# A change to a kernel

A Trainium2 kernel in Tile. Each change is traced through the code before it is run; then its result is given, and at the end why.

## The inputs

From the reference program:

~~~python
D_MODEL = 1024
BATCH = 1
SEQ = 512
DEPTH = 2
GRID_W = 64
CTX_LEN = 256
N_MIXERS = 3
N_A_LAYERS = (DEPTH + 2) // N_MIXERS
N_B_LAYERS = (DEPTH + 1) // N_MIXERS
N_C_LAYERS = DEPTH // N_MIXERS
BLOCK = 128
WINDOW = 128
BAND = BLOCK + 2 * WINDOW
A_HEAD_DIM = 64
A_HEADS = D_MODEL // A_HEAD_DIM
A_KV_HEADS = A_HEADS // 4
A_GROUP = A_HEADS // A_KV_HEADS
A_Q_DIM = A_HEADS * A_HEAD_DIM
A_KV_DIM = A_KV_HEADS * A_HEAD_DIM
A_QKV_DIM = A_Q_DIM + 2 * A_KV_DIM
CHUNK = 128
B_WIDTH = D_MODEL
B_GROUPS = 8
B_GROUP_W = B_WIDTH // B_GROUPS
C_HEAD_DIM = 128
C_HEADS = D_MODEL // C_HEAD_DIM
C_KV_HEADS = C_HEADS // 2
C_GROUP = C_HEADS // C_KV_HEADS
C_Q_DIM = C_HEADS * C_HEAD_DIM
C_KV_DIM = C_KV_HEADS * C_HEAD_DIM
C_QKV_DIM = C_Q_DIM + 2 * C_KV_DIM
FFN_HIDDEN = int(math.ceil(8 * D_MODEL / 3 / 256)) * 256
ROPE_THETA = 10000.0
RMS_EPS = 1e-6
LN_EPS = 1e-5
NEG_INF = -1e30
kernel_name = 'hybrid_interleaved_dit_prefix_ctx'
_drawn_inputs = setup_inputs
def setup_inputs(seed: int = 0) -> dict:
    key = jax.random.key(seed)
    ks = jax.random.split(key, 24)
    def nrm(k, shape, scale):
        return jax.random.normal(k, shape, jnp.float32) * scale
    d = D_MODEL
    return {
        'x': nrm(ks[0], (BATCH, SEQ, d), 1.0),
        'c': nrm(ks[1], (BATCH, d), 1.0),
        'ctx': nrm(ks[2], (BATCH, CTX_LEN, d), 1.0),
        'c_ctx': nrm(ks[3], (d,), 1.0),
        'ada_w': nrm(ks[4], (DEPTH, d, 6 * d), 0.5 * d ** -0.5),
        'ada_b': nrm(ks[5], (DEPTH, 6 * d), 0.01),
        'norm_g': 1.0 + nrm(ks[6], (DEPTH, 4, d), 0.01),
        'ffn_w_in': nrm(ks[7], (DEPTH, d, 2 * FFN_HIDDEN), d ** -0.5),
        'ffn_w_out': nrm(ks[8], (DEPTH, FFN_HIDDEN, d), FFN_HIDDEN ** -0.5),
        'a_w_qkv': nrm(ks[9], (N_A_LAYERS, d, A_QKV_DIM), d ** -0.5),
        'a_w_o': nrm(ks[10], (N_A_LAYERS, A_Q_DIM, d), A_Q_DIM ** -0.5),
        'a_sink': nrm(ks[11], (N_A_LAYERS, A_HEADS), 0.5),
        'b_w_in': nrm(ks[12], (N_B_LAYERS, d, 2 * B_WIDTH), d ** -0.5),
        'b_b_in': nrm(ks[13], (N_B_LAYERS, 2 * B_WIDTH), 0.01),
        'b_ln_g': 1.0 + nrm(ks[14], (N_B_LAYERS, B_WIDTH), 0.01),
        'b_ln_b': nrm(ks[15], (N_B_LAYERS, B_WIDTH), 0.01),
        'b_w_s': nrm(ks[16], (N_B_LAYERS, B_GROUPS, CHUNK, CHUNK), CHUNK ** -0.5),
        'b_b_s': 1.0 + nrm(ks[17], (N_B_LAYERS, B_GROUPS, CHUNK), 0.02),
        'b_w_o': nrm(ks[18], (N_B_LAYERS, B_WIDTH, d), B_WIDTH ** -0.5),
        'c_w_qkv': nrm(ks[19], (N_C_LAYERS, d, C_QKV_DIM), d ** -0.5),
        'c_w_o': nrm(ks[20], (N_C_LAYERS, C_Q_DIM, d), C_Q_DIM ** -0.5),
        'c_q_g': 1.0 + nrm(ks[21], (N_C_LAYERS, C_HEAD_DIM), 0.01),
        'c_k_g': 1.0 + nrm(ks[22], (N_C_LAYERS, C_HEAD_DIM), 0.01),
    }
def setup_inputs(seed=0):
    import zlib
    import numpy as np
    out = dict(_drawn_inputs(seed))
    spreads = {}
    factors = {'norm_g': 6.111,
     'a_sink': 8.0,
     'b_b_in': 44.381,
     'b_ln_g': 64.0,
     'b_ln_b': 64.0,
     'b_b_s': 55.801}
    for name, (base, spread) in spreads.items():
        noise = np.random.default_rng([zlib.crc32(name.encode()), seed]).standard_normal(out[name].shape)
        drawn = base * np.exp(spread * noise) if base else spread * noise
        out[name] = jnp.asarray(drawn.astype(out[name].dtype))
    for name, factor in factors.items():
        out[name] = (out[name] * factor).astype(out[name].dtype)
    return out
~~~

## The kernel

This version passes the check below. Parts that the changes do not touch are left out, as marked.

~~~python
from contextlib import ExitStack
import concourse.bass as bass
import concourse.tile as tile
from concourse import mybir
from concourse._compat import with_exitstack
F32 = mybir.dt.float32
F32R = mybir.dt.float32r
BF16 = mybir.dt.bfloat16
AF = mybir.ActivationFunctionType
ALU = mybir.AluOpType
AX = mybir.AxisListType
P = 128
D = 1024
KC = D // P
SEQ = 512
NT = SEQ // P
CTX = 256
NCT = CTX // P
HEADS = 16
KVH = 4
GRP = HEADS // KVH
HD = 64
FF = 2816
NFF = FF // P
G8 = 8
RMS_EPS = 1e-6
LN_EPS = 1e-5
NEG = -1e30
NKEY = SEQ + CTX
@with_exitstack
def backbone_kernel(ctx: ExitStack, tc: tile.TileContext, a, out):
    nc = tc.nc
    PSUM = bass.MemoryType.PSUM
    def pool(name, bufs=1, **kw):
        return tc.tile_pool(name=name, bufs=bufs, reuse_waits="tile", **kw)
    base = ctx.enter_context(pool("base"))
    def dma(dst, src):
        nc.sync.dma_start(out=dst, in_=src)
    def split(hi, lo, src):
        nc.scalar.copy(out=hi, in_=src)
        nc.vector.tensor_tensor(out=lo, in0=src, in1=hi.bitcast(F32), op=ALU.subtract)
    def small(k, name):
        return base.tile([P, k], F32, name=name, tag="small", bufs=12)
    mhalf = base.tile([P, 1], F32, name="mhalf")
    nc.vector.memset(mhalf, -0.5)
    def rstd_of(ms, eps, name):
        r = small(1, name)
        nc.vector.tensor_scalar(out=r, in0=ms, scalar1=eps, scalar2=None, op0=ALU.add)
        nc.gpsimd.tensor_tensor(out=r, in0=r, in1=mhalf, op=ALU.pow)
        return r
    def mean_square(src, name, bias=None):
        ms = small(1, name)
        junk = base.tile([P, D], BF16, name="junk", tag="junk", bufs=1)
        nc.scalar.activation(out=junk, in_=src, func=AF.Square, scale=1.0 / 32.0, accum_out=ms,
                             **({} if bias is None else {"bias": bias}))
        return ms
    def vec(name, cols=D):
        return base.tile([P, cols], F32, name=name, tag="vec", bufs=6)
# ... lines 59 to 65 stand in the diff
        def __init__(self, srcs):
            self.srcs, self.raws, self.parts = srcs, {}, {}
            self.n_raw = self.n_split = 0
        def _fetch(self, upto):
            while self.n_raw < min(upto, len(self.srcs)):
                t = raw("w_raw")
                dma(t, self.srcs[self.n_raw])
                self.raws[self.n_raw] = t
                self.n_raw += 1
        def ahead(self, i, n=2):
            while self.n_split < min(i + n, len(self.srcs)):
                u = self.n_split
                self._fetch(u + 1)
                t, got = self.raws.pop(u), []
                for h in range(2):
                    hi = base.tile([P, D], F32R, name="w_hi", tag="w_hi", bufs=4)
                    lo = base.tile([P, D], F32R, name="w_lo", tag="w_lo", bufs=4)
                    split(hi, lo, t[:, h * D:(h + 1) * D])
                    got.append((hi, lo))
                self.parts[u] = got
                self.n_split += 1
            if n == 2:
                self._fetch(i + 3)
        def get(self, i, n=2):
# ... lines 90 to 101 stand in the diff
    dma(ident, a["ident"])
    cols = base.tile([P, 3 * KC], F32, name="cols")
# ... lines 104 to 110 stand in the diff
    ones32 = small(1, "ones32")
    nc.vector.memset(ones32, 1.0)
    nc.scalar.copy(out=ones, in_=ones32.to_broadcast([P, P]))
    nsink = base.tile([P, HEADS], F32, name="nsink")
# ... lines 115 to 176 stand in the diff
                return
    attn = pool("attn")
    attn_p = attn.__enter__()
# ... lines 180 to 189 stand in the diff
    psA_p = psA.__enter__()
    def slotA(name):
# ... lines 192 to 392 stand in the diff
            nc.vector.tensor_tensor_reduce(out=s, in0=s, in1=msk, scale=1.0, scalar=-3.0e38,
# ... lines 394 to 400 stand in the diff
        nc.vector.tensor_tensor(out=st[:, 0:4], in0=st[:, 4:8], in1=sinks[:, g * GRP:(g + 1) * GRP], op=ALU.add)
        nc.scalar.activation(out=st[:, 12:16], in_=st[:, 0:4], func=AF.Exp)
        nc.vector.tensor_tensor(out=st[:, 8:12], in0=st[:, 8:12], in1=st[:, 12:16], op=ALU.add)
        nc.vector.reciprocal(out=st[:, 12:16], in_=st[:, 8:12])
        for j in range(GRP):
            nc.gpsimd.tensor_scalar(out=probs[j][:, 0:n], in0=probs[j][:, 0:n], scalar1=st[:, 12 + j:13 + j],
                                    scalar2=1.0, op0=ALU.mult, op1=ALU.mult)
        return kt, probs
    def values(t, g, kt, probs):
# ... lines 410 to 416 stand in the diff
            hi, lo = pt[:, 0:512], pt[:, 512:1024]
            split(hi, lo, ps)
# ... lines 419 to 447 stand in the diff
    def chain(t, ps, G, nxt):
        r = rstd_of(mean_square(ps, "msy"), RMS_EPS, "ry")
        tmp = big("tmp")
        nc.vector.scalar_tensor_tensor(out=tmp[:, 0:D], in0=ps, scalar=r, in1=G, op0=ALU.mult, op1=ALU.mult)
        nc.vector.tensor_tensor(out=x[:, t, :], in0=x[:, t, :], in1=tmp[:, 0:D], op=ALU.add)
        if nxt is None:
            dma(out[t], x[:, t, :])
            return
        S, B, H = nxt
# ... lines 457 to 491 stand in the diff
        return st
    def new_h():
        return hb.tile([P, 2 * KC, SEQ], F32R, name="H", tag="H", bufs=1)
    def ffn(layer, H, nxt_of, bg=None):
        with pool(f"ffn{layer}") as fp:
            act = fp.tile([P, NFF, SEQ], F32, name="act")
            def unit(ps, parts, c0, c1):
                for z in range(2):
                    dst = ps[:, z * 512 + c0:z * 512 + c1]
                    for k in range(KC):
                        hi, lo = (p[:, (k % 4) * 256 + z * P:(k % 4) * 256 + (z + 1) * P] for p in parts[k // 4])
# ... lines 503 to 511 left out
            for c in range(0, SEQ, 256):
                for n in range(2):
                    unit(p0[n], w0[n], c, c + 256)
            for n in range(2):
                gated(n, p0[n])
            for n in range(2, NFF):
                ps = slot("f")
# ... lines 519 to 543 stand in the diff
    rows = [vec("brow0")] + [gp.tile([P, D], F32, name=f"row{i}", tag="rows", bufs=2) for i in range(2)]
    for i in range(3):
        dma(rows[i], a["brow"][i].partition_broadcast(P))
    bs = vec("bs")
    dma(bs, a["bs"].partition_broadcast(P))
    bu = base.tile([P, KC], F32, name="bu")
    dma(bu, a["bu"])
    wraw = raw("ws_raw")
    dma(wraw[:, 0:D], a["ws"])
    whi = gp.tile([P, D], F32R, name="ws_hi")
    wlo = gp.tile([P, D], F32R, name="ws_lo")
# ... lines 555 to 558 left out
    parts = [ws.get(GM0), ws.get(GM0 + 1)]
# ... lines 560 to 564 left out
    parts = [ws.get(GM0 + 2), ws.get(GM0 + 3)]
    for t in range(NT):
# ... lines 567 to 570 left out
        tmp = big("vtmp")
        v, w = tmp[:, 0:D], tmp[:, D:]
        nc.vector.tensor_tensor(out=v, in0=v_ps[t], in1=rows[0], op=ALU.add)
        s = small(1, "vsum")
        nc.scalar.activation(out=w, in_=v, func=AF.Gelu, accum_out=s)
        mu = small(2, "mu")
        nc.vector.tensor_scalar(out=mu[:, 0:1], in0=s, scalar1=1.0 / D, scalar2=None, op0=ALU.mult)
        nc.vector.tensor_scalar(out=mu[:, 1:2], in0=s, scalar1=-1.0 / D / 32.0, scalar2=None, op0=ALU.mult)
        r = rstd_of(mean_square(w, "var", bias=mu[:, 1:2]), LN_EPS, "rv")
        nc.vector.tensor_scalar(out=v, in0=w, scalar1=mu[:, 0:1], scalar2=r, op0=ALU.subtract, op1=ALU.mult)
# ... lines 581 to 587 stand in the diff
        for n in range(NT):
            dst = ps[:, n * P:(n + 1) * P]
            c = slice(g * P, (g + 1) * P)
# ... lines 591 to 597 stand in the diff
        nc.vector.tensor_tensor(out=uT, in0=uT, in1=m, op=ALU.mult)
    uTs = {}
    for u in range(4):
        parts = ws.get(GM0 + 4 + u)
        ps = slot("u")
        for z in range(2):
            g = 2 * u + z
            dst = ps[:, z * 512:(z + 1) * 512]
            for k in range(KC):
                hi, lo = (p[:, (k % 4) * 256 + z * P:(k % 4) * 256 + (z + 1) * P] for p in parts[k // 4])
                nc.tensor.matmul(dst, hi, H[:, k, :], start=k == 0, stop=False)
                nc.tensor.matmul(dst, hi, H[:, KC + k, :], start=False, stop=False)
                nc.tensor.matmul(dst, lo, H[:, k, :], start=False, stop=k == KC - 1)
            uT = gp.tile([P, SEQ], F32, name="uT", tag="uT", bufs=8)
            nc.scalar.activation(out=uT, in_=dst, func=AF.Gelu, bias=bu[:, g:g + 1])
            uTs[g] = uT
# ... lines 614 to 628 stand in the diff
    cont = np.ascontiguousarray
    def rows(w):
        return w.reshape(-1, 2, P, D).transpose(0, 2, 1, 3).reshape(-1, P, 2 * D)
    def pair_cols(wa, wb):
        n = wa.shape[1] // P
        s = np.stack([wa.reshape(KC, P, n, P), wb.reshape(KC, P, n, P)], axis=3)
        return s.transpose(2, 1, 0, 3, 4).reshape(n, P, 2 * D)
# ... lines 636 to 652 stand in the diff
    o["cols"] = cont(np.concatenate([col(g["ada_b"][0, :D]), col(g["ada_b"][0, D:2 * D]), col(g["norm_g"][0, 0])], axis=1))
    o["cc"] = cont(np.concatenate([col(g["c"][0]), col(g["c_ctx"])], axis=1))
    o["x"] = cont(g["x"].reshape(NT, P, D))
    o["ctx"] = cont(g["ctx"].reshape(NCT, P, D))
    o["norm_g"] = cont(g["norm_g"])
    o["sink"] = cont(g["a_sink"][0])
    o["brow"] = cont(np.stack([g["b_b_in"][0, D:], g["b_ln_g"][0], g["b_ln_b"][0]]))
# ... lines 660 to 664 left out
    prev = np.where(i[None, :] >= i[:, None], 0.0, NEG).astype(np.float32)
    nxt = np.where(i[None, :] <= i[:, None], 0.0, NEG).astype(np.float32)
# ... lines 667 to 672 left out
    cos = np.cos(ang.astype(np.float64)).astype(np.float32)
    sin = np.sin(ang.astype(np.float64)).astype(np.float32)
# ... lines 675 to 688 left out
~~~

## The check

Each version is built for the chip and then run in the instruction-level simulator with its race detector on. The run must end, and the outputs must be finite and agree with the reference within bounds. A version can fail by a data race, a semaphore race, a deadlock, NaN or inf, wrong values, a read of memory that it has not written, or a refusal by the build. The simulator fills memory that was never written with NaN and refuses most reads of bytes that still belong to an earlier tile. Tile gives a tile its slot at its first write; tiles of one tag take their slots in the order in which the code first writes them, while other ready work may be reordered; a deadlock over slots is found when the kernel is built. The race detector takes semaphore waits and drains, with what follows from them, as order. Queue order serves between TensorE's matmuls and transposes, except in the row-tile case below; on another engine it does not order a compute instruction's write after an earlier compute instruction's read, whatever the distance. It also counts as data races, when nothing orders them, two engines on one PSUM bank and 32-partition quadrant, reads included; two matmuls from different row tiles of one tiling mode into one bank and quadrant; and two Pool instructions in which different Q7 cores both read or both write the same 16 partitions, the cores being counted from each operand's start partition. A wait on an engine's compute instruction covers its earlier compute instructions. Most reads of SBUF or PSUM bytes last written under another tensor's name are refused, padding included.

## Change 1, to the kernel above

~~~diff
--- before.py
+++ after.py
@@ -59,7 +59,7 @@
     def big(name):
         return base.tile([P, 2 * D], F32, name=name, tag="big", bufs=2)
     def stage(name):
-        return base.tile([P, D], F32R, name=name, tag="stg", bufs=3)
+        return base.tile([P, D], F32R, name=name, tag="stg", bufs=4)
     def raw(name):
         return base.tile([P, 2 * D], F32, name=name, tag="raw", bufs=2)
     class Stream:
@@ -90,12 +90,28 @@
             self.ahead(i, n)
             return self.parts[i]
     W = a["w"]
+    W = a["w"]
+    QKV0, NQ = 0, 6
     QKV0, NQ = 0, 6
     WO0 = NQ
+    WO0 = NQ
+    F1 = [WO0 + 4, WO0 + 4 + 33 + 12]
     F1 = [WO0 + 4, WO0 + 4 + 33 + 12]
     F2 = [F1[0] + 22, F1[1] + 22]
+    F2 = [F1[0] + 22, F1[1] + 22]
+    GM0 = F2[0] + 11
     GM0 = F2[0] + 11
     ws = Stream([W[u] for u in range(F2[1] + 11)])
+    ws = Stream([W[u] for u in range(F2[1] + 11)])
+    def mm3(dst, lh, ll, rh, rl, first, last):
+        nc.tensor.matmul(dst, lh, rh, start=first, stop=False)
+        nc.tensor.matmul(dst, lh, rl, start=False, stop=False)
+        nc.tensor.matmul(dst, ll, rh, start=False, stop=last)
+    def mm_a(ps, lh, ll, whi, wlo, first, last):
+        for i, (l, w) in enumerate(((lh, whi), (lh, wlo), (ll, whi))):
+            for n in range(2):
+                nc.tensor.matmul(ps[:, n * 512:(n + 1) * 512], l, w[:, n * 512:(n + 1) * 512],
+                                 start=first and i == 0, stop=last and i == 2)
     cc = base.tile([P, 2 * KC], F32, name="cc")
     dma(cc, a["cc"])
     ident = base.tile([P, P], F32, name="ident")
@@ -104,7 +120,6 @@
     dma(cols, a["cols"])
     sinks = base.tile([P, HEADS], F32, name="sinks")
     dma(sinks, a["sink"].partition_broadcast(P))
-    x = base.tile([P, NT, D], F32, name="x")
     sc = base.tile([P, 2 * KC], F32, name="sc")
     nc.scalar.activation(out=sc, in_=cc, func=AF.Silu)
     ones = base.tile([P, P], F32R, name="ones")
@@ -115,62 +130,51 @@
     nc.vector.tensor_scalar(out=nsink, in0=sinks, scalar1=-1.0, scalar2=None, op0=ALU.mult)
     sc1 = base.tile([P, KC], F32, name="sc1")
     nc.vector.tensor_scalar(out=sc1, in0=cols[:, KC:2 * KC], scalar1=1.0, scalar2=None, op0=ALU.add)
-    def ada_pair(layer, pair, psp, tag, finish):
-        acc = [vec("acc0"), vec("acc1")]
-        for h in range(2):
-            nc.gpsimd.memset(acc[h], 0.0)
-            dma(acc[h][0:1, :], a["ada_b"][layer, pair][:, h * D:(h + 1) * D])
-        yield
-        for k in range(KC):
-            t = raw("ada_raw")
-            dma(t, a["ada"][layer, pair, k])
-            for h in range(2):
-                nc.vector.scalar_tensor_tensor(out=acc[h], in0=t[:, h * D:(h + 1) * D], scalar=sc[:, k:k + 1],
-                                               in1=acc[h], op0=ALU.mult, op1=ALU.add)
-            yield
-        for h in range(2):
-            hi, lo = stage("acc_hi"), stage("acc_lo")
-            split(hi, lo, acc[h])
-            ps = psp.tile([P, D], F32, name="ada_ps", tag=tag)
-            for part in (hi, lo):
-                for n in range(2):
-                    nc.tensor.matmul(ps[:, n * 512:(n + 1) * 512], ones, part[:, n * 512:(n + 1) * 512],
-                                     start=part is hi, stop=part is lo)
-            finish(h, ps)
-            yield
-    def norm_row(layer, j):
-        t = vec("norm_row")
+    V = {}
+    def norm_row(layer, j, name):
+        t = vec(name)
         dma(t, a["norm_g"][layer, j].partition_broadcast(P))
         return t
-    def shift_vec(ps, name):
-        t = vec(name)
-        nc.scalar.copy(out=t, in_=ps)
-        return t
-    def scale_vec(ps, layer, j, name):
-        g = norm_row(layer, j)
-        nc.vector.scalar_tensor_tensor(out=g, in0=ps, scalar=1.0, in1=g, op0=ALU.add, op1=ALU.mult)
-        return g
-    def gate_vec(ps, layer, j, name):
-        g = norm_row(layer, j)
-        nc.vector.tensor_tensor(out=g, in0=ps, in1=g, op=ALU.mult)
-        return g
-    V = {}
-    def ada_finish(layer, pair):
-        def f(h, ps):
-            s = 2 * pair + h
-            if s == 0:
-                V[layer, "Bm"] = shift_vec(ps, "Bm")
-            elif s == 1:
-                V[layer, "Sm"] = scale_vec(ps, layer, 0, "Sm")
-            elif s == 2:
-                V[layer, "Gm"] = gate_vec(ps, layer, 1, "Gm")
-            elif s == 3:
-                V[layer, "Bf"] = shift_vec(ps, "Bf")
-            elif s == 4:
-                V[layer, "Sf"] = scale_vec(ps, layer, 2, "Sf")
+    def ada_section(layer, s, bank, on_pool=False):
+        acc = vec("acc")
+        nc.gpsimd.memset(acc, 0.0)
+        dma(acc[0:1, :], a["ada_b"][layer, s])
+        yield
+        for u in range(KC // 2):
+            t = raw("ada_raw")
+            dma(t, a["ada"][layer, s, u])
+            for h in range(2):
+                w, f = t[:, h * D:(h + 1) * D], sc[:, 2 * u + h:2 * u + h + 1]
+                if on_pool:
+                    for c in range(0, D, 512):
+                        wc, ac = w[:, c:c + 512], acc[:, c:c + 512]
+                        nc.gpsimd.tensor_scalar(out=wc, in0=wc, scalar1=f, scalar2=1.0, op0=ALU.mult, op1=ALU.mult)
+                        nc.gpsimd.tensor_tensor(out=ac, in0=ac, in1=wc, op=ALU.add)
+                else:
+                    nc.vector.scalar_tensor_tensor(out=acc, in0=w, scalar=f, in1=acc, op0=ALU.mult, op1=ALU.add)
+                yield
+        hi, lo = stage("acc_hi"), stage("acc_lo")
+        split(hi, lo, acc)
+        if s in (0, 3):
+            row = vec("shift")
+        else:
+            row = norm_row(layer, {1: 0, 2: 1, 4: 2, 5: 3}[s], "gain")
+        for c in range(0, D, 512):
+            ps = bank("ada_ps")[:, 0:512]
+            nc.tensor.matmul(ps, ones, hi[:, c:c + 512], start=True, stop=False)
+            nc.tensor.matmul(ps, ones, lo[:, c:c + 512], start=False, stop=True)
+            r = row[:, c:c + 512]
+            if s in (0, 3):
+                nc.scalar.copy(out=r, in_=ps)
+            elif s in (1, 4):
+                nc.vector.scalar_tensor_tensor(out=r, in0=ps, scalar=1.0, in1=r, op0=ALU.add, op1=ALU.mult)
             else:
-                V[layer, "Gf"] = gate_vec(ps, layer, 3, "Gf")
-        return f
+                nc.vector.tensor_tensor(out=r, in0=ps, in1=r, op=ALU.mult)
+            yield
+        V[layer, s] = row
+    def ada(layer, sections, bank, on_pool=()):
+        for s in sections:
+            yield from ada_section(layer, s, bank, s in on_pool)
     def run(bg, n=1):
         for _ in range(n):
             if next(bg, "end") == "end":
@@ -180,10 +184,8 @@
     khi = attn_p.tile([P, KVH, NKEY], F32R, name="khi")
     klo = attn_p.tile([P, KVH, NKEY], F32R, name="klo")
     vhl = attn_p.tile([P, NT + NCT, KVH, 2 * HD], F32R, name="vhl")
-    hbA = pool("hbA")
-    hbA_p = hbA.__enter__()
-    HA = hbA_p.tile([P, 2 * KC, SEQ], F32R, name="HA")
-    rope = hbA_p.tile([P, NT, 96], F32, name="rope")
+    HA = attn_p.tile([P, 2 * KC, SEQ], F32R, name="HA")
+    rope = attn_p.tile([P, NT, 96], F32, name="rope")
     first = pool("first")
     first_p = first.__enter__()
     psA = pool("psA", bufs=4, space=PSUM)
@@ -192,201 +194,176 @@
         return psA_p.tile([P, D], F32, name=name, tag="b2")
     xnT = [vec(f"xnT{i}") for i in range(4)]
     cnT = [vec(f"cnT{i}") for i in range(2)]
-    for t in range(NT):
-        dma(x[:, t, :], a["x"][t])
+    def ada0_fetch(k):
+        t = (raw if k % 2 else big)("ada0")
+        dma(t, a["ada0"][k])
+        return t
+    ada0 = {0: ada0_fetch(0)}
+    xin = []
+    for t in range(NT + NCT):
+        xn = base.tile([P, D], F32, name="xn", tag="stg", bufs=4)
+        dma(xn, a["x"][t] if t < NT else a["ctx"][t - NT])
+        xin.append(xn)
+        if t == 1:
+            ada0[1] = ada0_fetch(1)
     dma(rope, a["rope"])
-    craw = big("ctx_raw")
-    for t in range(NCT):
-        dma(craw[:, t * D:(t + 1) * D], a["ctx"][t])
     for t in range(NT + NCT):
-        src = x[:, t, :] if t < NT else craw[:, (t - NT) * D:(t - NT + 1) * D]
-        r = rstd_of(mean_square(src, "ms0"), RMS_EPS, "r0")
-        xn = base.tile([P, D], F32, name="xn", tag="stg", bufs=3)
-        nc.vector.tensor_scalar(out=xn, in0=src, scalar1=r, scalar2=None, op0=ALU.mult)
+        xn = xin[t]
+        r = rstd_of(mean_square(xn, "ms0"), RMS_EPS, "r0")
+        nc.vector.tensor_scalar(out=xn, in0=xn, scalar1=r, scalar2=None, op0=ALU.mult)
         ps = slotA("xT")
         for k in range(KC):
             nc.tensor.transpose(ps[:, k * P:(k + 1) * P], xn[:, k * P:(k + 1) * P], ident)
-        if t < NT:
-            for q in range(4):
-                d = xnT[q].rearrange("p (k s) -> p k s", k=2)[:, :, t * P:(t + 1) * P]
-                s = ps[:, q * 256:(q + 1) * 256].rearrange("p (k s) -> p k s", k=2)
-                if q % 2:
-                    nc.vector.tensor_copy(out=d, in_=s)
+        kk = 2 if t < NT else 4
+        c0 = (t if t < NT else t - NT) * P
+        for q, dst in enumerate(xnT if t < NT else cnT):
+            nc.scalar.copy(out=dst.rearrange("p (k s) -> p k s", k=kk)[:, :, c0:c0 + P],
+                           in_=ps[:, q * kk * P:(q + 1) * kk * P].rearrange("p (k s) -> p k s", k=kk))
+    def columns(acc, k, name):
+        ps = slotA(name)
+        for j in range(2):
+            nc.tensor.transpose(ps[:, j * P:(j + 1) * P], acc[:, j * P:(j + 1) * P], ident)
+        red, sb = small(2, "red"), small(2, "sb")
+        nc.vector.tensor_reduce(out=red, in_=ps[:, 0:2 * P].rearrange("p (j s) -> p j s", j=2), axis=AX.X, op=ALU.add)
+        nc.vector.tensor_tensor(out=sb[:, 0:1], in0=red[:, 0:1], in1=cols[:, k:k + 1], op=ALU.add)
+        nc.vector.tensor_scalar(out=sb[:, 1:2], in0=red[:, 1:2], scalar1=sc1[:, k:k + 1],
+                                scalar2=cols[:, 2 * KC + k:2 * KC + k + 1], op0=ALU.add, op1=ALU.mult)
+        return sb
+    def modulated(hi, lo, src, sb, n):
+        hf = first_p.tile([P, n], F32, name="hf", tag=f"hf{n}", bufs=2 if n == SEQ else 1)
+        nc.scalar.activation(out=hf, in_=src, func=AF.Identity, scale=sb[:, 1:2], bias=sb[:, 0:1])
+        split(hi, lo, hf)
+    kv_ps = [slotA("kv_lat0"), slotA("kv_lat1"), slotA("kv_ctx")]
+    for k in range(KC):
+        src = ada0.pop(k) if k in ada0 else ada0_fetch(k)
+        acc = first_p.tile([P, 256], F32, name="acc0", tag="acc0", bufs=2)
+        nc.vector.tensor_scalar(out=acc, in0=src[:, 0:256], scalar1=sc[:, 0:1], scalar2=None, op0=ALU.mult)
+        for r in range(1, KC):
+            nc.vector.scalar_tensor_tensor(out=acc, in0=src[:, r * 256:(r + 1) * 256],
+                                           scalar=sc[:, r:r + 1], in1=acc, op0=ALU.mult, op1=ALU.add)
+        accc = first_p.tile([P, 256], F32, name="accc", tag="accc", bufs=2)
+        for hh in range(2):
+            prod = first_p.tile([P, D], F32, name="prod", tag="prod", bufs=1)
+            for r in range(4):
+                i = hh * 4 + r
+                s, d, f = src[:, i * 256:(i + 1) * 256], prod[:, r * 256:(r + 1) * 256], sc[:, KC + i:KC + i + 1]
+                if r:
+                    nc.scalar.activation(out=d, in_=s, func=AF.Copy, scale=f)
                 else:
-                    nc.scalar.copy(out=d, in_=s)
-        else:
-            c0 = (t - NT) * P
-            for q in range(2):
-                d = cnT[q].rearrange("p (k s) -> p k s", k=4)[:, :, c0:c0 + P]
-                s = ps[:, q * 512:(q + 1) * 512].rearrange("p (k s) -> p k s", k=4)
-                if q % 2:
-                    nc.vector.tensor_copy(out=d, in_=s)
-                else:
-                    nc.scalar.copy(out=d, in_=s)
-    kv_ps = [slotA("kv_lat0"), slotA("kv_lat1")]
-    kvc_ps = slotA("kv_ctx")
-    for k in range(KC):
-        src = (raw if k % 2 else big)("ada0")
-        dma(src, a["ada0"][k])
-        acc = first_p.tile([P, 512], F32, name="acc0", tag="acc0", bufs=2)
-        nc.vector.tensor_scalar(out=acc[:, 0:256], in0=src[:, 0:256], scalar1=sc[:, 0:1], scalar2=None, op0=ALU.mult)
-        for r in range(1, KC):
-            nc.vector.scalar_tensor_tensor(out=acc[:, 0:256], in0=src[:, r * 256:(r + 1) * 256],
-                                           scalar=sc[:, r:r + 1], in1=acc[:, 0:256], op0=ALU.mult, op1=ALU.add)
-        nc.vector.tensor_scalar(out=acc[:, 256:512], in0=src[:, 0:256], scalar1=sc[:, KC:KC + 1], scalar2=None, op0=ALU.mult)
-        for r in range(1, KC):
-            nc.vector.scalar_tensor_tensor(out=acc[:, 256:512], in0=src[:, r * 256:(r + 1) * 256],
-                                           scalar=sc[:, KC + r:KC + r + 1], in1=acc[:, 256:512],
-                                           op0=ALU.mult, op1=ALU.add)
-        ps = slotA("accT")
-        for j in range(4):
-            nc.tensor.transpose(ps[:, j * P:(j + 1) * P], acc[:, j * P:(j + 1) * P], ident)
-        red = small(4, "red")
-        nc.vector.tensor_reduce(out=red, in_=ps[:, 0:512].rearrange("p (j s) -> p j s", j=4),
-                                axis=AX.X, op=ALU.add)
-        sb = small(4, "sb")
-        rv = red.rearrange("p (l s) -> p l s", s=2)
-        nc.vector.tensor_scalar(out=sb[:, 0:2], in0=rv[:, :, 0], scalar1=cols[:, k:k + 1], scalar2=None, op0=ALU.add)
-        nc.vector.tensor_scalar(out=sb[:, 2:4], in0=rv[:, :, 1], scalar1=sc1[:, k:k + 1],
-                                scalar2=cols[:, 2 * KC + k:2 * KC + k + 1], op0=ALU.add, op1=ALU.mult)
-        hf = first_p.tile([P, 768], F32, name="hf", tag="hf", bufs=1)
-        hc = first_p.tile([P, 512], F32R, name="hc", tag="hc", bufs=2)
-        xk = xnT[k // 2][:, (k % 2) * 512:(k % 2 + 1) * 512]
-        ck = cnT[k // 4][:, (k % 4) * 256:(k % 4 + 1) * 256]
-        nc.scalar.activation(out=hf[:, 0:512], in_=xk, func=AF.Identity, scale=sb[:, 2:3], bias=sb[:, 0:1])
-        nc.scalar.activation(out=hf[:, 512:768], in_=ck, func=AF.Identity, scale=sb[:, 3:4], bias=sb[:, 1:2])
-        split(HA[:, k, :], HA[:, KC + k, :], hf[:, 0:512])
-        split(hc[:, 0:256], hc[:, 256:512], hf[:, 512:768])
+                    nc.gpsimd.tensor_scalar(out=d, in0=s, scalar1=f, scalar2=1.0, op0=ALU.mult, op1=ALU.mult)
+            nc.gpsimd.tensor_tensor(out=prod[:, 0:512], in0=prod[:, 0:512], in1=prod[:, 512:1024], op=ALU.add)
+            if hh == 0:
+                nc.gpsimd.tensor_tensor(out=accc, in0=prod[:, 0:256], in1=prod[:, 256:512], op=ALU.add)
+            else:
+                nc.gpsimd.tensor_tensor(out=accc, in0=accc, in1=prod[:, 0:256], op=ALU.add)
+                nc.gpsimd.tensor_tensor(out=accc, in0=accc, in1=prod[:, 256:512], op=ALU.add)
+        sb = columns(acc, k, "accT")
+        modulated(HA[:, k, :], HA[:, KC + k, :], xnT[k // 2][:, (k % 2) * 512:(k % 2 + 1) * 512], sb, SEQ)
         if k % 4 == 0:
             parts = ws.get(k // 4, 1)
         whi, wlo = (p[:, (k % 2) * 512:(k % 2 + 1) * 512] for p in parts[(k % 4) // 2])
-        for t in range(NT + NCT):
-            if t < NT:
-                dst = kv_ps[t // 2][:, (t % 2) * 512:(t % 2 + 1) * 512]
-                lh, ll = HA[:, k, t * P:(t + 1) * P], HA[:, KC + k, t * P:(t + 1) * P]
-            else:
-                j = t - NT
-                dst = kvc_ps[:, j * 512:(j + 1) * 512]
-                lh, ll = hc[:, j * P:(j + 1) * P], hc[:, 256 + j * P:256 + (j + 1) * P]
-            nc.tensor.matmul(dst, lh, whi, start=k == 0, stop=False)
-            nc.tensor.matmul(dst, lh, wlo, start=False, stop=False)
-            nc.tensor.matmul(dst, ll, whi, start=False, stop=k == KC - 1)
+        for t in range(NT):
+            mm3(kv_ps[t // 2][:, (t % 2) * 512:(t % 2 + 1) * 512], HA[:, k, t * P:(t + 1) * P],
+                HA[:, KC + k, t * P:(t + 1) * P], whi, wlo, k == 0, k == KC - 1)
+        sbc = columns(accc, k, "acccT")
+        hc = first_p.tile([P, 512], F32R, name="hc", tag="hc", bufs=2)
+        modulated(hc[:, 0:256], hc[:, 256:512], cnT[k // 4][:, (k % 4) * 256:(k % 4 + 1) * 256], sbc, CTX)
+        for t in range(NCT):
+            mm3(kv_ps[2][:, t * 512:(t + 1) * 512], hc[:, t * P:(t + 1) * P], hc[:, 256 + t * P:256 + (t + 1) * P],
+                whi, wlo, k == 0, k == KC - 1)
     first.__exit__(None, None, None)
-    qpool = pool("qpool", side="right")
-    qT = qpool.__enter__().tile([P, HEADS, SEQ], F32R, name="qT")
-    def rotate(dst, src, src_sb, t, heads, tmp):
-        s4 = src.rearrange("p (h z d) -> p h z d", h=heads, z=2)
-        b4 = src_sb.rearrange("p (h z d) -> p h z d", h=heads, z=2)
-        m4 = tmp.rearrange("p (h z d) -> p h z d", h=heads, z=2)
-        d4 = dst.rearrange("p (h z d) -> p h z d", h=heads, z=2)
-        cos = rope[:, t, 0:32].unsqueeze(1).to_broadcast([P, heads, 32])
+    att = pool("att")
+    att_p = att.__enter__()
+    def rotate(dst, src, tmp, t, nt, heads):
+        s4, d4, m4 = (v.rearrange("p (t h z d) -> p t h z d", t=nt, h=heads, z=2) for v in (src, dst, tmp))
+        def table(c):
+            return rope[:, t:t + nt, c:c + 32].unsqueeze(2).to_broadcast([P, nt, heads, 32])
         for z in range(2):
-            sin = rope[:, t, 32 + 32 * z:64 + 32 * z].unsqueeze(1).to_broadcast([P, heads, 32])
-            nc.gpsimd.tensor_tensor(out=m4[:, :, z, :], in0=b4[:, :, 1 - z, :], in1=sin, op=ALU.mult)
-            nc.vector.tensor_tensor(out=d4[:, :, z, :], in0=s4[:, :, z, :], in1=cos, op=ALU.mult)
+            nc.gpsimd.tensor_tensor(out=m4[:, :, :, z, :], in0=s4[:, :, :, 1 - z, :], in1=table(32 + 32 * z), op=ALU.mult)
+            nc.vector.tensor_tensor(out=d4[:, :, :, z, :], in0=s4[:, :, :, z, :], in1=table(0), op=ALU.mult)
         nc.vector.tensor_tensor(out=dst, in0=dst, in1=tmp, op=ALU.add)
+    def q_project(dst, parts, t, ks):
+        for k in ks:
+            hi, lo = (p[:, (k % 4) * 256:(k % 4 + 1) * 256] for p in parts[k // 4])
+            mm3(dst, HA[:, k, t * P:(t + 1) * P], HA[:, KC + k, t * P:(t + 1) * P], hi, lo, k == 0, k == KC - 1)
+    def q_rotate(qsb, t):
+        tmp = vec("qr")
+        qr, qm = tmp[:, 0:512], tmp[:, 512:1024]
+        rotate(qr, qsb, qm, t, 2, GRP)
+        qs = stage("qs").rearrange("p (h d) -> p h d", h=8)
+        q3 = qr.rearrange("p (h d) -> p h d", h=8)
+        nc.scalar.activation(out=qs[:, :, 0:HD], in_=q3, func=AF.Copy, scale=HD ** -0.5)
+        nc.vector.scalar_tensor_tensor(out=qs[:, :, HD:], in0=q3, scalar=HD ** -0.5,
+                                       in1=qs[:, :, 0:HD].bitcast(F32), op0=ALU.mult, op1=ALU.subtract)
+        return qs
+    def q_turn(qT, qs, t, bank):
+        for i in range(2):
+            ps = bank("qT_ps")[:, 0:512]
+            for h in range(GRP):
+                nc.tensor.transpose(ps[:, h * P:(h + 1) * P], qs[:, i * GRP + h, :].bitcast(F32), ident)
+            nc.scalar.copy(out=qT[:, :, (t + i) * P:(t + i + 1) * P], in_=ps.rearrange("p (h s) -> p h s", h=GRP))
+    def new_qT():
+        return att_p.tile([P, GRP, SEQ], F32R, name="qT", tag="qT", bufs=2)
+    q_sb = []
+    parts = ws.get(2)
+    q_ps = slotA("q0")
+    for t in range(NT):
+        q_project(q_ps[:, t * 256:(t + 1) * 256], parts, t, range(KC))
+        if t % 2:
+            qsb = vec("qsb")[:, 0:512]
+            nc.scalar.copy(out=qsb, in_=q_ps[:, (t // 2) * 512:(t // 2 + 1) * 512])
+            q_sb.append(qsb)
     for t in range(NT + NCT):
-        src = (kv_ps[t // 2] if t < NT else kvc_ps)[:, (t % 2) * 512:(t % 2 + 1) * 512]
+        src = kv_ps[t // 2][:, (t % 2) * 512:(t % 2 + 1) * 512]
         kr = vec("kr")
         k2 = kr[:, 0:512].rearrange("p (h w d) -> p h w d", h=KVH, w=2)
+        kt = vec("kt")
+        nc.scalar.copy(out=kr[:, 512:768], in_=src[:, 0:256])
+        vs = src[:, 256:512].rearrange("p (h d) -> p h d", h=KVH)
+        split(vhl[:, t, :, 0:HD], vhl[:, t, :, HD:], vs)
+        ksrc = kr[:, 512:768]
         if t < NT:
-            nc.scalar.copy(out=kr[:, 512:768], in_=src[:, 0:256])
-            kt = vec("kt")
-            rotate(kt[:, 0:256], src[:, 0:256], kr[:, 512:768], t, KVH, kt[:, 256:512])
+            rotate(kt[:, 0:256], ksrc, kt[:, 256:512], t, 1, KVH)
             ksrc = kt[:, 0:256]
-        else:
-            ksrc = src[:, 0:256]
         for w in range(2):
             nc.scalar.copy(out=k2[:, :, w, :], in_=ksrc.rearrange("p (h d) -> p h d", h=KVH))
-        vs = src[:, 256:512].rearrange("p (h d) -> p h d", h=KVH)
-        split(vhl[:, t, :, 0:HD], vhl[:, t, :, HD:], vs)
         ps = slotA("kT")
         for h in range(KVH):
             nc.tensor.transpose(ps[:, h * P:(h + 1) * P], kr[:, h * P:(h + 1) * P], ident)
         split(khi[:, :, t * P:(t + 1) * P], klo[:, :, t * P:(t + 1) * P],
               ps[:, 0:512].rearrange("p (h s) -> p h s", h=KVH))
-    def mm_a(ps, lh, ll, whi, wlo, first, last):
-        seq = ((lh, whi), (lh, wlo), (ll, whi))
-        for i, (l, w) in enumerate(seq):
-            for n in range(2):
-                nc.tensor.matmul(ps[:, n * 512:(n + 1) * 512], l, w[:, n * 512:(n + 1) * 512],
-                                 start=first and i == 0, stop=last and i == 2)
-    bg = ada_pair(0, 1, psA_p, "b2", ada_finish(0, 1))
-    q_ps = [slotA(f"q{t}") for t in range(NT)]
-    for u in range(4):
-        parts = ws.get(2 + u)
-        for h in range(2):
-            k = 2 * u + h
-            for t in range(NT):
-                mm_a(q_ps[t], HA[:, k, t * P:(t + 1) * P], HA[:, KC + k, t * P:(t + 1) * P],
-                     *parts[h], k == 0, k == KC - 1)
-            run(bg)
-    run(bg)
-    for t in range(NT):
-        qsb = vec("qsb")
-        nc.scalar.copy(out=qsb, in_=q_ps[t])
-        qr, qm = vec("qr"), vec("qm")
-        rotate(qr, q_ps[t], qsb, t, HEADS, qm)
-        for hh in range(2):
-            qs = stage("qs").rearrange("p (h d) -> p h d", h=8)
-            q3 = qr[:, hh * 512:(hh + 1) * 512].rearrange("p (h d) -> p h d", h=8)
-            nc.scalar.activation(out=qs[:, :, 0:HD], in_=q3, func=AF.Copy, scale=HD ** -0.5)
-            nc.vector.scalar_tensor_tensor(out=qs[:, :, HD:], in0=q3, scalar=HD ** -0.5,
-                                           in1=qs[:, :, 0:HD].bitcast(F32), op0=ALU.mult, op1=ALU.subtract)
-            ps = slotA("qT_ps")
-            for h in range(8):
-                nc.tensor.transpose(ps[:, h * P:(h + 1) * P], qs[:, h, :].bitcast(F32), ident)
-            s = ps.rearrange("p (h s) -> p h s", h=8)
-            d = qT[:, hh * 8:hh * 8 + 8, t * P:(t + 1) * P]
-            if hh:
-                nc.vector.tensor_copy(out=d, in_=s)
-            else:
-                nc.scalar.copy(out=d, in_=s)
-    for _ in bg:
-        pass
+    qT = new_qT()
+    for i in range(2):
+        q_turn(qT, q_rotate(q_sb[i], 2 * i), 2 * i, slotA)
     psA.__exit__(None, None, None)
-    hbA.__exit__(None, None, None)
-    att = pool("att")
-    att_p = att.__enter__()
     psS = pool("psS", space=PSUM)
     psS_p = psS.__enter__()
     mask = att_p.tile([P, 7 * P], F32, name="mask")
     dma(mask, a["mask"])
     oT = [big("oT0"), big("oT1")]
+    def bank_q(name):
+        return psS_p.tile([P, 512], F32, name=name, tag="q", bufs=1)
+    def bank_t(name):
+        return psS_p.tile([P, 512], F32, name=name, tag="pT", bufs=2)
     def blocks(t):
         if t == 0:
-            return [0, 1, 4, 5], 1
+            return [0, 1, 4, 5], 0, 1, [(0, 2), (2, 4)]
         if t == NT - 1:
-            return [4, 5, t - 1, t], 3
-        return [t - 1, t, t + 1, 4, 5], 0
-    def runs(kt):
-        got, i = [], 0
-        while i < len(kt):
-            j = i + 1
-            while j < len(kt) and kt[j] == kt[j - 1] + 1 and j != 4:
-                j += 1
-            got.append((i, j))
-            i = j
-        return got
-    def scores(t, g):
-        kt, m0 = blocks(t)
-        if len(kt) == 5:
-            off = P
-            rs = [(0, 3), (3, 5)]
-        else:
-            off = 0
-            rs = [(0, 2), (2, 4)]
+            return [4, 5, t - 1, t], 0, 3, [(0, 2), (2, 4)]
+        return [t - 1, t, t + 1, 4, 5], P, 0, [(0, 3), (3, 5)]
+    def scores(t, g, qT):
+        kt, off, m0, runs = blocks(t)
         n = len(kt) * P
         msk = mask[:, m0 * P:m0 * P + n]
-        st = att_p.tile([P, 16], F32, name="st", tag="st", bufs=4)
+        st = att_p.tile([P, 16], F32, name="st", tag="st", bufs=3)
         probs = []
         for j in range(GRP):
             h = g * GRP + j
             ps = psS_p.tile([P, D], F32, name="s_ps", tag="s", bufs=2)
-            for i, (c0, c1) in enumerate(rs):
+            q = qT[:, j, t * P:(t + 1) * P]
+            for c0, c1 in runs:
                 dst = ps[:, off + c0 * P:off + c1 * P]
                 k0 = kt[c0] * P
-                q = qT[:, h, t * P:(t + 1) * P]
                 nc.tensor.matmul(dst, q, khi[:, g, k0:k0 + (c1 - c0) * P], start=True, stop=False)
                 nc.tensor.matmul(dst, q, klo[:, g, k0:k0 + (c1 - c0) * P], start=False, stop=True)
             s = ps[:, off:off + n]
@@ -394,7 +371,7 @@
                                            op0=ALU.add, op1=ALU.max, accum_out=st[:, j:j + 1])
             nc.vector.tensor_scalar(out=st[:, 4 + j:5 + j], in0=st[:, j:j + 1], scalar1=-1.0,
                                     scalar2=nsink[:, h:h + 1], op0=ALU.mult, op1=ALU.min)
-            p = att_p.tile([P, 5 * P], F32, name="p", tag="p", bufs=6)
+            p = att_p.tile([P, 5 * P], F32, name="p", tag="p", bufs=8)
             nc.scalar.activation(out=p[:, 0:n], in_=s, func=AF.Exp, bias=st[:, 4 + j:5 + j],
                                  accum_out=st[:, 8 + j:9 + j])
             probs.append(p)
@@ -410,7 +387,7 @@
         o = psS_p.tile([P, 512], F32, name="o_ps", tag="o", bufs=1)
         nb = len(kt)
         for i in range(nb):
-            ps = psS_p.tile([P, 512], F32, name="pT_ps", tag="pT", bufs=3)
+            ps = bank_t("pT_ps")
             for j in range(GRP):
                 nc.tensor.transpose(ps[:, j * P:(j + 1) * P], probs[j][:, i * P:(i + 1) * P], ident)
             pt = stage("pt")
@@ -419,29 +396,52 @@
             v = vhl[:, kt[i], g, :]
             nc.tensor.matmul(o, v, hi, start=i == 0, stop=False)
             nc.tensor.matmul(o, v, lo, start=False, stop=i == nb - 1)
-        tmp = att_p.tile([HD, 512], F32, name="o_lo", tag="o_lo", bufs=2)
-        nc.scalar.copy(out=tmp, in_=o[HD:P, :])
-        ov = o[0:HD, :].rearrange("p (c z s) -> p c z s", c=2, z=2)
-        tv = tmp.rearrange("p (c z s) -> p c z s", c=2, z=2)
         dst = oT[g // 2].rearrange("p (c s) -> p c s", c=4)
+        parts = []
         for z in range(2):
-            nc.vector.tensor_tensor(out=dst[z * HD:(z + 1) * HD, (g % 2) * 2:(g % 2) * 2 + 2, t * P:(t + 1) * P],
-                                    in0=ov[:, :, z, :], in1=tv[:, :, z, :], op=ALU.add)
-    todo = [(t, g) for g in range(KVH) for t in range(NT)]
+            tmp = att_p.tile([HD, 512], F32, name="o_sb", tag=f"o_sb{z}", bufs=1)
+            nc.scalar.copy(out=tmp, in_=o[z * HD:(z + 1) * HD, :])
+            parts.append(tmp.rearrange("p (c z s) -> p c z s", c=2, z=2))
+        for z in range(2):
+            nc.gpsimd.tensor_tensor(out=dst[z * HD:(z + 1) * HD, (g % 2) * 2:(g % 2) * 2 + 2, t * P:(t + 1) * P],
+                                    in0=parts[0][:, :, z, :], in1=parts[1][:, :, z, :], op=ALU.add)
+    def filler(g):
+        if g == KVH:
+            while True:
+                yield None
+        parts = ws.get(2 + g)
+        nq = new_qT()
+        for i in range(2):
+            ps = bank_q("q_ps")
+            q_project(ps[:, 0:256], parts, 2 * i, range(KC))
+            yield nq
+            q_project(ps[:, 256:512], parts, 2 * i + 1, range(KC))
+            qsb = vec("qsb")[:, 0:512]
+            nc.scalar.copy(out=qsb, in_=ps)
+            q_turn(nq, q_rotate(qsb, 2 * i), 2 * i, bank_t)
+            yield nq
+    bg = ada(0, (2, 3, 4), bank_q, on_pool=(2, 3))
     prev = None
-    for n, (t, g) in enumerate(todo):
-        cur = (t, g, *scores(t, g))
-        if prev is not None:
-            values(*prev)
-        prev = cur
-        if n == len(todo) - 3:
-            ws.ahead(WO0 - 1)
+    for g in range(KVH):
+        fill = filler(g + 1)
+        for t in range(NT):
+            cur = (t, g, *scores(t, g, qT))
+            if prev is not None:
+                values(*prev)
+            nq = next(fill)
+            run(bg, 2)
+            prev = cur
+        qT = nq
     values(*prev)
+    for _ in bg:
+        pass
     psS.__exit__(None, None, None)
     att.__exit__(None, None, None)
-    qpool.__exit__(None, None, None)
     attn.__exit__(None, None, None)
     hb = ctx.enter_context(pool("hb"))
+    x = hb.tile([P, NT, D], F32, name="x")
+    for t in range(NT):
+        dma(x[:, t, :], a["x"][t])
     psM = ctx.enter_context(pool("psM", bufs=4, space=PSUM))
     def slot(name):
         return psM.tile([P, D], F32, name=name, tag="b2")
@@ -457,35 +457,30 @@
         r = rstd_of(mean_square(x[:, t, :], "msx"), RMS_EPS, "rx")
         h = tmp[:, D:2 * D]
         nc.vector.scalar_tensor_tensor(out=h, in0=x[:, t, :], scalar=r, in1=S, op0=ALU.mult, op1=ALU.mult)
-        nc.vector.tensor_tensor(out=h, in0=h, in1=B, op=ALU.add)
+        nc.gpsimd.tensor_tensor(out=h, in0=h, in1=B, op=ALU.add)
         pt = slot("hT")
         for k in range(KC):
             nc.tensor.transpose(pt[:, k * P:(k + 1) * P], h[:, k * P:(k + 1) * P], ident)
         split(H[:, 0:KC, t * P:(t + 1) * P], H[:, KC:, t * P:(t + 1) * P],
               pt.rearrange("p (k s) -> p k s", k=KC))
-    def down(u0, nu, lhs, G, nxt_of, tail=1, bg=None):
+    def down(u0, nu, lhs, G, nxt_of, bg=None):
         ps = [slot(f"y{t}") for t in range(NT)]
         nk = 2 * nu
-        def chunk(k, st, t, parts):
-            mm_a(ps[t], st[:, t * P:(t + 1) * P], st[:, 512 + t * P:512 + (t + 1) * P], *parts, k == 0, k == nk - 1)
-        for u in range(nu - tail):
-            parts = ws.get(u0 + u)
-            for h in range(2):
-                st = lhs(2 * u + h)
-                for t in range(NT):
-                    chunk(2 * u + h, st, t, parts[h])
+        for u in [*range(nu - 2), None]:
+            todo = []
+            for v in ([u] if u is not None else [nu - 2, nu - 1]):
+                parts = ws.get(u0 + v)
+                todo += [(2 * v + h, lhs(2 * v + h), parts[h]) for h in range(2)]
+            if u is None:
+                nxt = nxt_of()
+            for t in range(NT):
+                for k, st, parts in todo:
+                    mm_a(ps[t], st[:, t * P:(t + 1) * P], st[:, 512 + t * P:512 + (t + 1) * P], *parts,
+                         k == 0, k == nk - 1)
+                if u is None:
+                    chain(t, ps[t], G, nxt)
             if bg is not None:
                 run(bg)
-        last = []
-        for u in range(nu - tail, nu):
-            parts = ws.get(u0 + u)
-            for h in range(2):
-                last.append((2 * u + h, lhs(2 * u + h), parts[h]))
-        nxt = nxt_of()
-        for t in range(NT):
-            for k, st, parts in last:
-                chunk(k, st, t, parts)
-            chain(t, ps[t], G, nxt)
     def staged(src):
         st = stage("st")
         split(st[:, 0:512], st[:, 512:1024], src)
@@ -519,25 +514,22 @@
                 unit(ps, ws.get(F1[layer] + n), 0, SEQ)
                 gated(n, ps)
                 if bg is not None:
-                    run(bg)
+                    run(bg, 2)
             if bg is not None:
                 for _ in bg:
                     pass
-            down(F2[layer], NFF // 2, lambda k: staged(act[:, k, :]), V[layer, "Gf"], nxt_of)
-    bg = ada_pair(0, 2, psM, "b2", ada_finish(0, 2))
-    for _ in bg:
-        pass
+            down(F2[layer], NFF // 2, lambda k: staged(act[:, k, :]), V[layer, 5], nxt_of)
     H = new_h()
-    down(WO0, 4, lambda k: staged(oT[k // 4][:, (k % 4) * 512:(k % 4 + 1) * 512]), V[0, "Gm"],
-         lambda: (V[0, "Sf"], V[0, "Bf"], H))
-    def pairs(layer, which):
-        for p in which:
-            yield from ada_pair(layer, p, psM, "b2", ada_finish(layer, p))
+    down(WO0, 4, lambda k: staged(oT[k // 4][:, (k % 4) * 512:(k % 4 + 1) * 512]), V[0, 2],
+         lambda: (V[0, 4], V[0, 3], H))
     Hn = []
     def to_gmlp():
         Hn.append(new_h())
-        return V[1, "Sm"], V[1, "Bm"], Hn[0]
-    ffn(0, H, to_gmlp, pairs(1, (0, 1)))
+        return V[1, 1], V[1, 0], Hn[0]
+    def later():
+        yield from ada(0, (5,), slot)
+        yield from ada(1, (0, 1, 2), slot)
+    ffn(0, H, to_gmlp, later())
     H = Hn.pop()
     gm = pool("gmlp")
     gp = gm.__enter__()
@@ -581,7 +573,7 @@
         nc.vector.tensor_tensor(out=v, in0=v, in1=rows[1], op=ALU.mult)
         nc.vector.tensor_tensor(out=v, in0=v, in1=rows[2], op=ALU.add)
         split(vhi[:, t, :], vlo[:, t, :], v)
-    bg = pairs(1, (2,))
+    bg = ada(1, (3, 4), slot)
     tt = {}
     def mixed(g, uT):
         ps = slot("mix")
@@ -591,7 +583,7 @@
             nc.tensor.matmul(dst, vhi[:, n, c], whi[:, c], start=True, stop=False)
             nc.tensor.matmul(dst, vhi[:, n, c], wlo[:, c], start=False, stop=False)
             nc.tensor.matmul(dst, vlo[:, n, c], whi[:, c], start=False, stop=True)
-        m = gp.tile([P, SEQ], F32, name="m", tag="m", bufs=2)
+        m = gp.tile([P, SEQ], F32, name="m", tag="m", bufs=1)
         nc.vector.tensor_tensor(out=m.rearrange("p (n s) -> p n s", n=NT),
                                 in0=ps[:, 0:512].rearrange("p (n s) -> p n s", n=NT),
                                 in1=bs[:, g * P:(g + 1) * P].unsqueeze(1).to_broadcast([P, NT, P]), op=ALU.add)
@@ -614,15 +606,15 @@
         if u >= 1:
             for g in (2 * u - 2, 2 * u - 1):
                 mixed(g, uTs[g])
-        run(bg, 2)
+        run(bg, 6)
     for g in (6, 7):
         mixed(g, uTs[g])
     for _ in bg:
         pass
     H = new_h()
-    down(GM0 + 8, 4, lambda k: staged(uTs[k]), V[1, "Gm"], lambda: (V[1, "Sf"], V[1, "Bf"], H))
+    down(GM0 + 8, 4, lambda k: staged(uTs[k]), V[1, 2], lambda: (V[1, 4], V[1, 3], H))
     gm.__exit__(None, None, None)
-    ffn(1, H, lambda: None)
+    ffn(1, H, lambda: None, ada(1, (5,), slot))
 def _layout(inputs):
     import numpy as np
     g = {k: np.asarray(v) for k, v in inputs.items()}
@@ -636,17 +628,18 @@
     qkv = g["a_w_qkv"][0]
     bw = g["b_w_in"][0]
     kv = qkv[:, D:].reshape(2, 4, P, 512).transpose(0, 2, 1, 3).reshape(2, P, 2 * D)
+    qcols = qkv[:, :D].reshape(KC, P, 4, 256).transpose(2, 1, 0, 3).reshape(4, P, 2 * D)
     def ffn(i):
         w = g["ffn_w_in"][i]
         return [pair_cols(w[:, :FF], w[:, FF:]), rows(g["ffn_w_out"][i])]
     ub = bw[:, :D].reshape(D, 4, 2, P)
-    units = [kv, rows(qkv[:, :D]), rows(g["a_w_o"][0]), *ffn(0), rows(bw[:, D:]),
+    units = [kv, qcols, rows(g["a_w_o"][0]), *ffn(0), rows(bw[:, D:]),
              pair_cols(ub[:, :, 0].reshape(D, 512), ub[:, :, 1].reshape(D, 512)),
              rows(g["b_w_o"][0]), *ffn(1)]
     o = {"w": np.concatenate(units, axis=0)}
     ada = g["ada_w"]
-    o["ada"] = cont(ada.reshape(2, KC, P, 3, 2 * D).transpose(0, 3, 1, 2, 4))
-    o["ada_b"] = cont(g["ada_b"].reshape(2, 3, 1, 2 * D))
+    o["ada"] = cont(ada.reshape(2, 4, 2, P, 6, D).transpose(0, 4, 1, 3, 2, 5).reshape(2, 6, 4, P, 2 * D))
+    o["ada_b"] = cont(g["ada_b"].reshape(2, 6, 1, D))
     a0 = ada[0][:, :2 * D].reshape(KC, P, 2, KC, P)
     o["ada0"] = cont(a0.transpose(3, 1, 0, 2, 4).reshape(KC, P, 2 * D))
     col = lambda v: v.reshape(KC, P).T
~~~

### Trace

1. Hunks in order.
- `stg` goes from 3 to 4 slots. The constants are repeated; `mm3` is new, `mm_a` moves up.
- `x` leaves `base`.
- `ada_pair` becomes `ada_section`: tags `vec`, `raw`, `stg`, a 512-column PSUM tile from `bank`.
- `HA` and `rope` move to `attn_p` and stay live through attention.
- Inputs load into six `stg` tiles; `columns`, `modulated`, `prod`, `accc` are new; Q is projected per group; `qT` has 2 slots in `att`.
- `psS` tags: `s` 2, `o` 1, `q` 1 (new), `pT` 2; `p` 8 slots, `st` 3.
- `values` ends on GpSimd through `o_sb0`, `o_sb1`; `filler` and `bg` are interleaved with the scores.
- `x` reloads in `hb`; `down` has a two-unit tail; the later `ada` calls are rescheduled; `m` has 1 slot.
- Layouts `qcols`, `ada`, `ada_b`.

2. SBUF in the attention phase. `base`: `vec` 24576, `big` 16384, `stg` 16384, `raw` 16384, `w_hi`+`w_lo` 32768, `junk` 2048, `ident`+`ones` 1024 = 109568 bytes plus small tiles. `attn`: 3 × 12288 + 32768 + 1536 = 71168. `att`: `qT` 16384, `mask` 3584, `p` 20480, `o_sb` 4096, `st` 192 = 44736. Total 225472 bytes, 220.2 KiB. The Trainium skill, "SBUF — State Buffer", gives 224 KiB active and about 208 KiB once the descriptor scratch is reserved. Does 220 KiB overflow? The earlier version held `x` 16384, `stg` 12288 and `qT` 32768 = 61440 bytes beside the same common tiles, `HA` and `rope` included. The new figure is 16384 + 44736 = 61120, which is 320 bytes lower than a total known to fit. In the gMLP phase the net growth is 2048 bytes (`stg` +4096, `m` −2048); `vhi` and `vlo` are declared in lines left out, so that total cannot be formed.

3. PSUM. `psS`: `s` 2 × 2 banks, `o` 1, `q` 1, `pT` 2 = 8 banks of 8. `psA`, trip k=0: `accT`, `kv_lat0`, `kv_lat1`, `acccT`, then `kv_ctx` takes the slot that `accT` freed after its `tensor_reduce`. From k=1 to k=7 three slots hold `kv_ps` and one rotates. `q0` takes that fourth slot and is freed by its two `qsb` copies before `kT` needs it. In `q0`, t=0 finishes its group in columns 0:256 before t=1 starts in 256:512, so no two groups are open in a bank.

4. Six `xn` tiles on four `stg` slots. `xn` 4 and 5 need the slots of `xn` 0 and 1, whose readers are `mean_square`, the scale and the transposes. Those need `ident`, `small`, `junk` and a `b2` slot, none of them behind the later loads. The six `xnT`/`cnT` tiles fill `vec` exactly, and the next `vec` tile, `qsb`, is written after the k loop. `raw`: `ada0[1]` and unit 0 make two of two at k=0. Each wait has a release ahead of it.

5. Counting `bg = ada(0, (2, 3, 4), bank_q, on_pool=(2, 3))`. A section yields 1 + 8 + 2 = 11 times. Section 2 takes calls 1 to 11, with `bank("ada_ps")` in calls 10 and 11. Section 3 takes calls 12 to 22, with `ada_ps` in 21 and 22. Section 4 takes 23 to 33, with `ada_ps` in 32 and 33. Trip n = 4g + t runs `run(bg, 2)`, calls 2n+1 and 2n+2. So `ada_ps` appears at n=4 and 5, twice at n=10, at n=15 and in the final drain.

6. Life of `q_ps`. `filler` writes `ps[:, 0:256]` and yields at t=0 and t=2. At t=1 and t=3 it writes the other half and runs `qsb = vec("qsb")[:, 0:512]`, `nc.scalar.copy(out=qsb, in_=ps)`. That copy is the only reader, so at even t with g < 3 the single `q` slot is held while `run(bg, 2)` is traced. Does an `ada_ps` traced there close a cycle?

7. n=4 (g=1, t=0), call 10, section 2. `ada_ps` waits for `q_ps`. The row comes from `norm_row`, first written by `dma(t, a["norm_g"]...)`, which needs no PSUM. At n=5 `qsb` follows it in `vec` order, finds a free slot, copies and frees `q`. `acc_hi` and `acc_lo` hold two `stg` slots, leaving two for `pt` and `qs`. This one resolves.

8. n=10 (g=2, t=2), calls 21 and 22, section 3. `fill = filler(3)`, and 3 is not `KVH`, so `q_ps` for i=1 is written first and holds `q`. Then `row = vec("shift")` has no DMA; its first write is `nc.scalar.copy(out=r, in_=ps)` with `ps = bank("ada_ps")`. The chain:
- `shift`'s first write needs the two `ada_ps` matmuls.
- `ada_ps` needs the `q` slot, `bufs=1`, written after `q_ps` in the code.
- `q_ps` is released by the copy into `qsb` at n=11.
- `qsb` has tag `vec` and is first written after `shift` in the code, so it cannot be written before `shift`.
Free `vec` slots do not help, since the order within the tag blocks it. The cycle is closed on every schedule.

9. n=15 (g=3). `filler(4)` only yields `None`, so section 4 would meet an empty `q` slot. `vec` there holds rows 2, 3, 4 and `acc`, four of six.

10. `down` tail. `ws.get(u0 + nu - 1)` splits the following unit while units nu−2 and nu−1 fill the four `w_hi` slots. That split is released by the t=3 matmuls, which read only the two live units and four `stg` tiles, four of four. `hT` takes the slot of `y{t}` after `chain` reads it, and `tmp` takes a `big` slot once `oT` is staged. No cycle forms here.

11. New operands. GpSimd reads `src`, `prod`, `accc`, `qsb`, `kr[:, 512:768]`, `o_sb` and `h`, all SBUF; the Trainium skill, "PSUM — Partial Sum Buffer", bars it from PSUM, and ScalarE copies stand in front of each PSUM source. The `values` add for z=1 reads partitions 0 to 63 and writes 64 to 127; the Trainium skill does not say whether that offset is refused on this engine. `kt` for t=4, 5 is declared and never written or read. `x` is loaded before `chain` reads it.

12. Layouts. `qcols[g]` holds row chunk k at columns k·256, matching `parts[k // 4]` and `(k % 4) * 256`. `ada[layer, s, u]` holds chunk 2u+h at half h, matching `sc[:, 2 * u + h]`.

13. Weighing. The cycle of step 8 follows from printed lines and holds on every schedule, and slot deadlocks are found at build, before any simulated race or value. The open points, gMLP space and the GpSimd partition offset, are only possible refusals. The forecast is a deadlock among `shift`, `ada_ps`, `q_ps` and `qsb` at g=2, t=2.

Verdict before the run: it deadlocks (chance of passing: 6 in 100).

### Result

The version deadlocked.

~~~text
DeadlockException: Deadlock detected!
Tile ada_ps_2630 (needed by I-2631, InstMatmult from kernel.py::164) is waiting for a slot of tag 'q' of pool 'psS' (bufs=1); all of that tag's slots are held by q_ps_2600.
Tile ada_raw_2982 (needed by I-2983, InstDMACopy from kernel.py::38) is waiting for a slot of tag 'raw' of pool 'base' (bufs=2); all of that tag's slots are held by ada_raw_2790, ada_raw_2886.
Tile s_ps_2908 (needed by I-2909, InstMatmult from kernel.py::367) is waiting for a slot of tag 's' of pool 'psS' (bufs=2); all of that tag's slots are held by s_ps_2890, s_ps_2899.
Tile p_2897 (needed by I-2898, InstActivation from kernel.py::375) is waiting for a slot of tag 'p' (without tag= or offset=, a tile's tag is its name) of pool 'att' (bufs=8); all of that tag's slots are held by p_2646, p_2655, p_2664, p_2673, p_2801, p_2810, p_2819, p_2828.
If the tiles on a line above must be live at the same time, raise bufs= for their tag or give some of them another tag.
  line 678, in kernel: with tile.TileContext(nc) as tc:
~~~

## Trying a fix

Step 8 found it: `ada_ps_2630`, needed by I-2631, waits on `q_ps_2600`; the `raw`, `s` and `p` lines follow. Making `acc` the shift row removes the late `vec` first write. Separately, step 11's z=1 Pool add writes partitions 64 to 127 with cores counted from 64; VectorE takes it.

~~~diff
--- before.py
+++ after.py
@@ -157,5 +157,5 @@
         split(hi, lo, acc)
         if s in (0, 3):
-            row = vec("shift")
+            row = acc
         else:
             row = norm_row(layer, {1: 0, 2: 1, 4: 2, 5: 3}[s], "gain")
@@ -404,5 +404,5 @@
             parts.append(tmp.rearrange("p (c z s) -> p c z s", c=2, z=2))
         for z in range(2):
-            nc.gpsimd.tensor_tensor(out=dst[z * HD:(z + 1) * HD, (g % 2) * 2:(g % 2) * 2 + 2, t * P:(t + 1) * P],
+            (nc.vector if z else nc.gpsimd).tensor_tensor(out=dst[z * HD:(z + 1) * HD, (g % 2) * 2:(g % 2) * 2 + 2, t * P:(t + 1) * P],
                                     in0=parts[0][:, :, z, :], in1=parts[1][:, :, z, :], op=ALU.add)
     def filler(g):
~~~

`acc` already owns its slot, so `qsb` can be written and frees `q` for `ada_ps`. The copy overwrites `acc` only after the split and the matmuls have used it, and `vec` needs one tile fewer in each shift section. The VectorE add removes the overlap of Pool cores 0 to 3 with cores 4 to 7 on partitions 64 to 127. The gMLP space total and later slot orders in left-out lines remain the main risks. Chance of passing: 72 in 100.

The patched version passed the check.

The run confirms that the slot cycle is gone; the patched version was not run on a chip. Using `acc` as the shift row cures the fault, which arose only in section 3 of layer 0; the shift sections of layer 1 take their PSUM tiles from `slot`, where no `q_ps` is held, and merely use one `vec` tile fewer. The matmuls read `hi` and `lo`, not `acc`, so of the two only the split has to use `acc` before the copy overwrites it. The VectorE edit was not tested alone and answers no message, so a race in the z=1 add is not proven; it gives up that half of the move to GpSimd. "the `raw`, `s` and `p` lines follow" is likely, not shown.

## Why change 1 failed

The deciding rule comes from the check's description, not a skill page: tiles of one tag are first written in the order in which the code writes them. It puts the first write of `qsb` behind that of `shift`, although `vec` has free slots. The message does not name the trip, but its numbers fit g=2, t=2: between `q_ps_2600` and `ada_ps_2630` the code makes 24 matmuls, two `stg` tiles, the two instructions of `split` and the `shift` tile, 29 numbers in all. The kernel before the change had neither tag `q` nor `filler`. Its background `ada_ps` shared tag `b2` with four `q_ps` tiles, but the nine `run(bg)` calls before their copies covered only the nine yields that come before `ada_ps`, so every `ada_ps` stood in the code after the reads of `q_ps`.

The row in `acc` has its first write at the section's start, from `nc.gpsimd.memset(acc, 0.0)`, which needs no PSUM.

On a chip. The build stops while the instructions are being ordered, so no program exists and nothing reaches a chip.

The trace in hindsight. Step 8 decided it, on the call count of step 5; both recount correctly. Step 11's reading of the GpSimd operands holds: values taken from the PSUM tiles `q_ps`, `kv_ps` and `o` reach GpSimd through ScalarE copies, and `h` and `accc` are computed from SBUF tiles. Its list leaves out `acc`, the `ada_raw` tile and `B`, which are SBUF too. Step 2 left the gMLP total unformed because of left-out lines; the patched version keeps the same SBUF tags and slot counts, and the build does not refuse them. The patched version no longer makes the GpSimd add into partitions 64 to 127, so its run does not settle that open point. Step 13 called that offset only a possible refusal and did not weigh the check's rule on Q7 cores, which counts two such Pool instructions as a data race when nothing orders them.

To carry over. When a generator yields while every slot of a tag is held, as with one `bufs=1` tile, and background work takes the same tag, count the yields to find the trips where they meet. Then check whether the holder's release needs anything that depends on the waiting tile, such as a write to a tile whose tag has an earlier first write that waits for it.
